# A change to a kernel

A Trainium2 kernel in raw Bass. Each change is traced through the code before it is run; then its result is given, and at the end why.

## The inputs

From the reference program:

~~~python
D_MODEL = 1024
BATCH = 1
SEQ = 256
DEPTH = 2
CHUNK = 64
HEAD_DIM = 64
N_SELF_HEADS = 12
N_DIFF_HEADS = 6
N_MEM_HEADS = 4
N_MEM = 256
SELF_WIDTH = N_SELF_HEADS * HEAD_DIM
MEM_WIDTH = N_MEM_HEADS * HEAD_DIM
IN_WIDTH = 3 * SELF_WIDTH + MEM_WIDTH
LEFT_CHUNKS = 8
BAND = (LEFT_CHUNKS + 1) * CHUNK
REL_CLIP = 128
N_REL = 2 * REL_CLIP + 1
Q_BLOCK = 128
D_FF = 2816
ROPE_THETA = 10000.0
EPS = 1e-6
NEG_INF = -1e30
N_MIXERS = 2
N_A_LAYERS = (DEPTH + 1) // 2
N_B_LAYERS = DEPTH // 2
DEPTH_2 = 1
N_MIXERS_2 = 3
N_LAYERS_A = len(range(0, DEPTH_2, N_MIXERS_2))
N_LAYERS_B = len(range(1, DEPTH_2, N_MIXERS_2))
N_LAYERS_C = len(range(2, DEPTH_2, N_MIXERS_2))
DEEPNORM_ALPHA = (2.0 * DEPTH_2) ** 0.25
DEEPNORM_BETA = (8.0 * DEPTH_2) ** -0.25
LN_EPS = 1e-5
A_HEADS = 8
A_HEAD_DIM = D_MODEL // A_HEADS
MOBA_BLOCK = 256
MOBA_TOPK = 3
MOBA_Q_CHUNK = 16
REL_BUCKETS = 32
REL_MAX_DIST = 128
B_GROUPS = 8
B_WIDTH = 2 * D_MODEL
B_CHUNK = 128
C_HEADS = 4
C_CHUNK = 64
def setup_inputs(seed=0):
    out = dict(first_inputs(seed))
    for name, value in second_inputs(seed + 1).items():
        if name != "x":
            out[name + "_2"] = value
    return out
def setup_inputs(seed=0):
    import zlib
    import numpy as np
    out = dict(_drawn_inputs(seed))
    spreads = {}
    factors = {'mem_norm': 6.696,
     'mem_q_norm': 8.0,
     'mem_k_norm': 8.0,
     'a_q_norm': 4.641,
     'a_k_norm': 6.18,
     'b_q_norm': 2.953,
     'b_k_norm': 2.827,
     'b_lambda_k1': 2.8,
     'b_lambda_k2': 2.752,
     'b_subln': 3.146,
     'moe_b_router_2': 2.833,
     'moe_b_gate_up_2': 8.0,
     'moe_b_down_2': 8.0}
    for name, (base, spread) in spreads.items():
        noise = np.random.default_rng([zlib.crc32(name.encode()), seed]).standard_normal(out[name].shape)
        drawn = base * np.exp(spread * noise) if base else spread * noise
        out[name] = __import__('jax').numpy.asarray(drawn.astype(out[name].dtype))
    for name, factor in factors.items():
        out[name] = (out[name] * factor).astype(out[name].dtype)
    return out
~~~

## The kernel

This version passes the check below. Parts that the changes do not touch are left out, as marked.

~~~python
from contextlib import ExitStack
import math
import numpy as np
import concourse.bass as bass
from concourse import mybir
F32 = mybir.dt.float32
F32R = mybir.dt.float32r
BF16 = mybir.dt.bfloat16
I32 = mybir.dt.int32
ALU = mybir.AluOpType
ACT = mybir.ActivationFunctionType
AX = mybir.AxisListType
P = 128
D = 1024
KT = D // P
TB = 2
S = TB * P
HD = 64
# ... lines 19 to 26 left out
LN_EPS = 1e-5
# ... lines 28 to 39 left out
RAW = 6
# ... lines 41 to 51 left out
SLOTS = 64
ROUNDS = S // SLOTS
# ... lines 54 to 56 left out
RING = 8
# ... lines 58 to 64 left out
def build(nc, a, out):
    with ExitStack() as ctx:
        sem = lambda name: ctx.enter_context(nc.semaphore(name))
        def sb(name, shape, dt=F32, stack=ctx):
            return stack.enter_context(nc.sbuf_tensor("sb_" + name, shape, dt))
# ... lines 70 to 82 left out
        stat = sb("stat", [P, 16])
# ... lines 84 to 99 left out
        ln1_gain = sb("ln1_gain", [P, D])
        turn_by = bt[:, 512:1024].rearrange("p (t b w d) -> p t b w d", t=2, b=TB, w=2)
        row_stats = sb("row_stats", [P, TB, 2, 6])
        mean_var = sb("mean_var", [P, TB, 2])
        late = ExitStack()
        down_bias = sb("down_bias", [N_E, D], stack=late)
        y_hi = sb("y_hi", [P, 512], F32R, late)
        y_lo = sb("y_lo", [P, 512], F32R, late)
        pick = sb("pick", [P, 2, TB, 4 * SLOTS], F32R, late)
        ln1_bias = sb("ln1_bias", [P, D], stack=late)
# ... lines 110 to 161 left out
        xs = sb("xs", [P, 2, 4, KT, SLOTS], stack=moe)
# ... lines 163 to 170 left out
        ps = ctx.enter_context(nc.psum_tensor("ps", [P, 8, 512], F32))
# ... lines 172 to 186 left out
        squared, std_made, rstd_made, normed = sem("squared"), sem("std_made"), sem("rstd_made"), sem("normed")
        eps_made, down_half, out_half, out_added = (
            sem("eps_made"), sem("down_half"), sem("out_half"), sem("out_added"))
# ... lines 190 to 210 left out
        ln_step, ln_var, ln_std, ln_rows = sem("ln_step"), sem("ln_var"), sem("ln_std"), sem("ln_rows")
# ... lines 212 to 224 left out
        folded, pickT_turned, pickT_made = sem("folded"), sem("pickT_turned"), sem("pickT_made")
        gates_made, quad_gates_made, gates_turned, gates_copied, down_bias_loaded, down_bias_added = (
            sem("gates_made"), sem("quad_gates_made"), sem("gates_turned"), sem("gates_copied"), sem("down_bias_loaded"),
# ... lines 228 to 234 stand in the diff
        c_ffn1 = lambda i: i * LAYER_C
        c_kv = lambda i: i * LAYER_C + FFN_C
        c_in = lambda i: c_kv(i) + KV_C
# ... lines 238 to 241 left out
        round_laps = lambda r: (ROUND_C // RING) * r
        step_t = lambda s: 4 + EXPERT_C * s
        used_no = lambda t, laps: MOE_C0 + t + 1 + RING * laps
        loaded_no = lambda t, laps: 16 * (t // RING + 1) + 16 * laps
# ... lines 246 to 254 left out
        def attention_groups(kind):
            groups = []
            if kind != "moba":
                groups = [dict(b=b, nk=TB, qk=[(12 + h // 2, 14 + h // 2, h % 2) for h in range(4)], bias=None,
# ... lines 259 to 262 left out
            if kind == "moba":
                for b in (1, 0):
                    for h0 in (0, 4):
                        groups.append(dict(b=b, nk=b + 1, qk=[(h, 8 + h, None) for h in range(h0, h0 + 4)],
                                           bias=(h0, 4), dv=P, v=("pr", 2 * D + h0 * P), o=h0 * P, n=4, diff=False))
            else:
                for b, h0 in order:
                    qk = [(h // 2, 6 + h // 2, h % 2) for h in range(h0, h0 + 4)]
                    if kind == "rel":
                        groups.append(dict(b=b, nk=b + 1, qk=qk, bias=(h0, 4), dv=HD, v=("pr", 2 * SELF_W + h0 * HD),
                                           o=h0 * HD, n=4, diff=False))
                    else:
                        groups.append(dict(b=b, nk=b + 1, qk=qk, bias=(0, 1), dv=2 * HD, v=("pr", 2 * SELF_W + h0 * HD),
# ... lines 276 to 292 left out
        def _(sp):
            def load_chunk(c, src, laps=0, shape=None):
                if c >= RAW or not isinstance(laps, int):
                    sp.wait_ge(lo_made, LAP * laps + (c - RAW + 1))
                dst = raw[:, c % RAW, :].rearrange("p (a n) -> p a n", a=shape)
                sp.dma_start(dst, src).then_inc(raw_loaded[c % RAW], 16)
# ... lines 299 to 326 left out
            def load_strips(n, dst, h0, heads):
                for h in range(heads):
                    src = bass.AP(ext, (n * 12 + h0 + h) * 512, [[1, P], [1, REL_W]])
                    sp.dma_start(dst[:, h, :], src).then_inc(strip_loaded, 16)
            tok = lambda t: t.rearrange("(b p) d -> p b d", p=P)
            rows = lambda v, n: bass.AP(v.tensor, v.offset, [[0, P], [1, n]])
# ... lines 333 to 339 left out
            def small_loads():
                sp.dma_start(mem, tok(a["mem"][0])).then_inc(mem_loaded, 16)
                for r in range(3):
                    sp.dma_start(qk_flat[32 * r:32 * r + 32, 0:2 * D], a["moe_b_gate_up_2"][0]).then_inc(bias_loaded, 16)
                sp.dma_start(flip[:], a["c_flip"]).then_inc(flip_loaded, 16)
                for n, name in enumerate(("b_lambda_q1", "b_lambda_k1", "b_lambda_q2", "b_lambda_k2", "b_q_norm",
                                          "b_k_norm")):
                    sp.dma_start(bc[:, HD * n:HD * (n + 1)], rows(a[name][0], HD)).then_inc(small_loaded, 16)
                sp.dma_start(bc[:, 384:512], rows(a["b_subln"][0], P)).then_inc(small_loaded, 16)
                sp.dma_start(inv_row[:], rows(a["c_inv_freq"], 32)).then_inc(small_loaded, 16)
# ... lines 350 to 378 left out
            def expert_chunk(part, e, j, t, laps=0):
# ... lines 380 to 384 left out
                if t >= RING or not isinstance(laps, int):
                    sp.wait_ge(chunk_used, used_no(t, laps) - RING)
                dst = slots[t % RING].rearrange("p (a n) -> p a n", a=4 if part == "down" else 2)
                sp.dma_start(dst, src).then_inc(slot_loaded[t % RING], 16)
            def last_loads(laps=0):
# ... lines 390 to 392 left out
                for j in range(2):
                    expert_chunk("down", N_E - 2, j, t + 4 + j, laps)
                expert_chunk("down", N_E - 1, 0, t + 6, laps)
                sp.wait_ge(chunk_used, used_no(t + 7, laps) - RING)
# ... lines 397 to 403 stand in the diff
                    for j in range(2):
                        expert_chunk("down", e, j, step_t(s) + 1 + j, laps)
                for j in range(max(1, first), 4):
                    expert_chunk("gate_up", e + 1, j, step_t(s) + 2 + j, laps)
# ... lines 408 to 412 left out
            sp.dma_start(ln0[:, 0, :], rows(a["ln_g_2"][0, 0], D)).then_inc(moe_loaded, 16)
            sp.dma_start(ln0[:, 1, :], rows(a["ln_b_2"][0, 0], D)).then_inc(moe_loaded, 16)
            sp.dma_start(wr[:], a["moe_w_router_2"][0].rearrange("(k p) e -> p k e", p=P)).then_inc(moe_loaded, 16)
            sp.dma_start(lg_row[:], rows(a["moe_b_router_2"][0], N_E)).then_inc(moe_loaded, 16)
# ... lines 417 to 427 left out
            sp.dma_start(ln1_gain[:], rows(a["ln_g_2"][0, 1], D)).then_inc(ln1_loaded, 16)
            sp.dma_start(ln1_bias[:], rows(a["ln_b_2"][0, 1], D)).then_inc(ln1_loaded, 16)
            step_loads(0, 0, first=2)
            sp.wait_ge(crowd_made, 1)
            more = sp.value_load(crowd_i[0:1, 0:1], min_val=0, max_val=ROUNDS - 1)
# ... lines 433 to 442 left out
                for e in range(N_E - 4, N_E - 2):
                    step_loads(e, e, laps)
                last_loads(laps)
# ... lines 446 to 458 stand in the diff
                src = qk_flat[0:96, t * D:(t + 1) * D]
                part = qk_flat[0:96, 3 * D:3 * D + 512].bitcast(BF16)
                if t == 1:
                    pool.tensor_scalar(src, src, 1.0, None, ALU.add).then_inc(bias_step, 1)
                    n += 1
                    pool.wait_ge(bias_step, n)
                for r in range(3):
                    if r:
                        pool.tensor_tensor(src, src, part, ALU.subtract).then_inc(bias_step, 1)
# ... lines 468 to 472 left out
                    last = pool.tensor_copy(bias_parts[32 * r:32 * r + 32, t * D:(t + 1) * D],
                                            part[32 * r:32 * r + 32, :])
                    if t < 1 or r < 2:
                        last.then_inc(bias_step, 1)
                        n += 1
                        pool.wait_ge(bias_step, n)
            last.then_inc(bias_made, 1)
# ... lines 480 to 496 left out
        def _(sc):
            def cut(c, laps=0):
# ... lines 499 to 501 left out
                sc.activation(w_hi[:, c % CUT, :], raw[:, c % RAW, :], ACT.Copy).then_inc(hi_made, 1)
            def warm(func):
                sc.activation(stat[:, 12:13], stat[:, 14:15], func)
            def norm(n, t, src, ready=None):
                warm(ACT.Sqrt)
                if t:
                    sc.wait_ge(turned, 4 * t)
                for b in range(TB):
                    if ready:
                        sc.wait_ge(*ready[b])
                    sc.activation(nat[:, b, :], src[:, b, :], ACT.Square,
                                  accum_out=stat[:, b:b + 1]).then_inc(squared, 1)
                    sc.wait_ge(squared, TB * n + b + 1)
                    sc.activation(stat[:, 4 + b:5 + b], stat[:, b:b + 1], ACT.Sqrt, bias=stat[:, 14:15],
                                  scale=1.0 / D).then_inc(std_made, 1)
            def turn(t, gain=None, base=0, part=range(4)):
                for q in part:
                    sc.wait_ge(turned, 4 * t + q + 1)
                    if gain is None:
                        sc.activation(xT_hi[:, 2 * q:2 * q + 2, :].rearrange("p a b -> p (a b)"), ps[:, q, :],
                                      ACT.Copy).then_inc(turn_hi, 1)
# ... lines 523 to 527 left out
            def ffn_step(g, c, slot, laps=0):
# ... lines 529 to 531 left out
                sc.activation(a_hi[:, slot, :], act[:, slot, :], ACT.Copy).then_inc(act_hi, 1)
# ... lines 533 to 593 left out
            def moba_keys():
                for t in range(8):
                    sc.wait_ge(qk_turned, 8 * 2 + 4 + t // 2 + 1)
                    sc.activation(qkT[:, 8 + t, :], ps[:, t // 2, (t % 2) * S:(t % 2 + 1) * S],
                                  ACT.Copy).then_inc(k_copied, 1)
            def sub_root(b):
                sc.wait_ge(sub_ms, 2 - b)
                sc.activation(sums[:, b, 0:6], sums[:, b, 0:6], ACT.Sqrt).then_inc(sub_std, 1)
            def attend(u0, groups, later_tiles=None, ending=None):
                turned_out = not groups[-1]["diff"]
                def exps(n):
                    g, u, p = groups[n], u0 + n, (u0 + n) % 2
                    sc.wait_ge(max_made, u + 1)
                    for h in range(4):
                        src = ps[:, 2 * p + h % 2, (h // 2) * S:(h // 2) * S + g["nk"] * P]
                        ins = sc.activation(prob[:, p, h, 0:g["nk"] * P], src, ACT.Exp, bias=soft[:, p, h:h + 1],
                                            accum_out=soft[:, p, 4 + h:5 + h])
                    ins.then_inc(prob_made, 1)
                def output_parts(n):
# ... lines 613 to 615 left out
                    sc.activation(turned_outputs(xT_hi, u, g), src, ACT.Copy).then_inc(o_hi, 1)
                def squares(n):
# ... lines 618 to 622 left out
                    for h in range(2):
                        ins = sc.activation(sq[:, h * P:(h + 1) * P], nat[:, g["b"], (h0 + h) * P:(h0 + h + 1) * P],
                                            ACT.Square, accum_out=sums[:, g["b"], h0 + h:h0 + h + 1])
# ... lines 626 to 629 left out
                def strip_part(h):
                    sc.activation(strip_parts[0][:, h:h + 4, :], strip[:, h:h + 4, :], ACT.Copy).then_inc(strip_hi, 1)
                def remainder():
# ... lines 633 to 638 left out
                    for n in range(len(groups)):
# ... lines 640 to 644 left out
                        sc.activation(probT[:].rearrange("p a b c -> p (a b c)")[:, 0:m],
                                      ps[:, 4:6, :].rearrange("p a b -> p (a b)")[:, 0:m],
                                      ACT.Copy).then_inc(probT_made, 1)
# ... lines 648 to 666 left out
            def first_layer_norm():
                warm(ACT.Sqrt)
                for b in range(TB):
                    sc.wait_ge(ln_var, b + 1)
# ... lines 671 to 680 stand in the diff
                sc.activation(sums[:, :, s0:s0 + 8], sums[:, :, s0:s0 + 8], ACT.Sqrt).then_inc(head_std, 1)
            def lambda_exps():
                sc.wait_ge(lam_step, 4)
# ... lines 684 to 690 left out
            def memory_norm(i):
                sc.wait_ge(mem_loaded, 16 * (i + 1))
                norm(n_of(i, T_MEM), t_of(i, T_MEM), mem)
# ... lines 694 to 700 stand in the diff
                norm(n_of(i, T_FFN1), t_of(i, T_FFN1), x, rows(3) if i else [(x_loaded, 16)] * TB)
                if i == 0:
                    sc.wait_ge(qscale_made, 1)
                    turn(0, gain0[T_FFN1], 0, range(1))
                    sc.wait_ge(raw_loaded[0], 16)
                    sc.activation(w_hi[:, 0, 0:CH // 2], raw[:, 0, 0:CH // 2], ACT.Copy).then_inc(first_hi, 1)
                    turn(0, gain0[T_FFN1], 0, range(1, 2))
                    sc.activation(w_hi[:, 0, CH // 2:CH], raw[:, 0, CH // 2:CH], ACT.Copy).then_inc(hi_made, 1)
# ... lines 709 to 713 left out
                norm(n_of(i, T_MIX), t_of(i, T_MIX), x, rows(4 * i + 1))
# ... lines 715 to 718 left out
                sc.activation(kvm[:], ps[:, 0:2, :], ACT.Copy).then_inc(proj_read, 1)
# ... lines 720 to 722 left out
                def first_root():
                    warm(ACT.Sqrt)
# ... lines 725 to 747 left out
            sc.activation(wr2[:, :, 0, :], wr[:], ACT.Copy).then_inc(wr_cut, 1)
            first_layer_norm()
            turn(t_moe)
            for b in range(TB):
                sc.activation(xn_hi[:, b, :], x[:, b, :], ACT.Copy).then_inc(xn_hi_made, 1)
            sc.wait_ge(logits_done, 1)
            sc.activation(lgT[:], ps[0:2 * N_E, 0, 0:S], ACT.Copy).then_inc(logits_copied, 1)
            sc.wait_ge(shifted, TB)
            sc.activation(share[:], share[:], ACT.Exp).then_inc(route_exp, 1)
            def read_gate(t, laps):
                sc.wait_ge(chunk_used, used_no(t, laps))
                sc.activation(h_rows[:, 0, :], ps[:, 0, :], ACT.Copy).then_inc(gate_read, 1)
            def gate_rows(e, bank=3):
                sc.wait_ge(folded, 2 * e + 1)
                sc.activation(m_sig, ps[:, bank, :], ACT.Sigmoid, scale=SWIGLU_ALPHA).then_inc(m_sig_made, 1)
                sc.activation(m_g, ps[:, bank, :], ACT.Copy).then_inc(m_g_made, 1)
            def turned_picks(e, par):
                sc.wait_ge(pickT_turned, e + 1)
                sc.activation(pickT[:], ps[:, 3, 0:S], ACT.Copy)
                sc.activation(slot_gate[:, par:par + 1], ps[:, 3, S:S + 1], ACT.Copy).then_inc(pickT_made, 1)
            def outputs(e, par, t, laps, bank=2):
                sc.wait_ge(pickT_made, e + 1)
                sc.wait_ge(chunk_used, used_no(t, laps))
                sc.activation(y_hi[:], ps[:, bank, :], ACT.Identity, scale=slot_gate[:, par:par + 1]).then_inc(y_hi_made, 1)
# ... lines 772 to 788 left out
            def first_round():
                for s in range(N_E - 2):
                    step(0, s, 0)
                    if s == BIAS_STEP:
                        sc.wait_ge(gates_turned, 1)
                        sc.activation(lgT[0:N_E, :], ps[0:N_E, 3, 0:S], ACT.Copy).then_inc(gates_copied, 1)
# ... lines 795 to 802 left out
            warm(ACT.Sigmoid)
            sc.wait_ge(crowd_made, 1)
            more = sc.value_load(crowd_i[0:1, 0:1], min_val=0, max_val=ROUNDS - 1)
            first_round()
# ... lines 807 to 813 stand in the diff
                ve.wait_ge(hi_made, c + 1 + LAP * laps)
                ve.tensor_tensor(w_lo[:, c % CUT, :], raw[:, c % RAW, :], w_hi[:, c % CUT, :].bitcast(F32),
                                 ALU.subtract).then_inc(lo_made, 1)
            def norm(n, src):
                for b in range(TB):
                    ve.wait_ge(std_made, TB * n + b + 1)
                    ve.reciprocal(stat[:, 6 + b:7 + b], stat[:, 4 + b:5 + b]).then_inc(rstd_made, 1)
                    ve.wait_ge(rstd_made, TB * n + b + 1)
                    ve.tensor_scalar(nat[:, b, :], src[:, b, :], stat[:, 6 + b:7 + b], None, ALU.mult).then_inc(normed, 1)
            def turn(t, gain=None, base=0, part=range(4)):
                for q in part:
                    ve.wait_ge(turn_hi, 4 * t + q + 1)
                    hi = xT_hi[:, 2 * q:2 * q + 2, :].bitcast(F32)
                    if gain is None:
                        ve.tensor_tensor(xT_lo[:, 2 * q:2 * q + 2, :].rearrange("p a b -> p (a b)"), ps[:, q, :],
                                         hi.rearrange("p a b -> p (a b)"), ALU.subtract).then_inc(turn_lo, 1)
                    else:
                        for k in (2 * q, 2 * q + 1):
                            ins = ve.scalar_tensor_tensor(
                                out=xT_lo[:, k, :], in0=ps[:, base + q, (k % 2) * S:(k % 2 + 1) * S],
                                scalar=gcol[:, gain + k:gain + k + 1], in1=xT_hi[:, k, :].bitcast(F32),
                                op0=ALU.mult, op1=ALU.subtract)
                        ins.then_inc(turn_lo, 1)
            def ffn_step(g, c, slot, laps=0):
# ... lines 838 to 843 left out
                ve.tensor_tensor(a_lo[:, slot, :], act[:, slot, :], a_hi[:, slot, :].bitcast(F32),
                                 ALU.subtract).then_inc(act_lo, 1)
            def ffn_phase(f, c0, others=(), last=None):
# ... lines 847 to 856 left out
                for it, other in enumerate(others):
# ... lines 858 to 864 left out
                for b in range(TB):
                    ve.wait_ge(*((down_half, f + 1), (chunk_used, c0 + FFN_C))[b])
                    if f == 3 and b == 1:
                        for h in range(2):
                            cols = x[:, b, 512 * h:512 * (h + 1)]
                            ve.scalar_tensor_tensor(out=cols, in0=ps[:, 6 + h, :], scalar=0.5, in1=cols, op0=ALU.mult,
                                                    op1=ALU.add).then_inc((x_half, x_updated)[h], 1)
                        continue
                    ve.scalar_tensor_tensor(out=x[:, b, :], in0=ps[:, 4 + 2 * b:6 + 2 * b, :].rearrange("p a b -> p (a b)"),
                                            scalar=0.5, in1=x[:, b, :], op0=ALU.mult, op1=ALU.add).then_inc(x_updated, 1)
            def project(g0, c0, n_groups, add=None, heads_of=None, stats=None, before_heads=None, before_second=None,
                        after_cuts=None, outs_before=0, bank0=4):
                for n in range(n_groups):
# ... lines 878 to 897 left out
                    if n == n_groups - 1:
                        for b in range(TB):
                            ve.wait_ge(*((out_half, outs_before + 1), (chunk_used, c + 2))[b])
                            cols = x[:, b, 512 * n:512 * (n + 1)]
                            ve.scalar_tensor_tensor(out=cols, in0=cols, scalar=add, in1=ps[:, bank + b, :], op0=ALU.mult,
                                                    op1=ALU.add).then_inc((out_added, proj_read)[b], 1)
                            if stats:
                                ve.wait_ge(*((out_added, outs_before + 1), (proj_read, g + 1))[b])
                                ve.bn_stats(row_stats[:, b, n, :], cols).then_inc(stats_made, 1)
# ... lines 907 to 909 left out
                    cols = x[:, :, 512 * n:512 * (n + 1)]
                    ve.scalar_tensor_tensor(out=cols, in0=cols, scalar=add, in1=ps[:, bank:bank + 2, :],
                                            op0=ALU.mult, op1=ALU.add).then_inc(proj_read, 1)
                    if stats:
                        ve.wait_ge(proj_read, g + 1)
                        for b in range(TB):
                            ve.bn_stats(row_stats[:, b, n, :], x[:, b, 512 * n:512 * (n + 1)]).then_inc(stats_made, 1)
# ... lines 917 to 919 left out
            def head_norms(i, n):
# ... lines 921 to 933 left out
                if n == 1:
                    if i == 0:
                        ve.wait_ge(ext_stored, 16)
                    for m, (src, c0, k, s1) in enumerate(spans):
                        rows = src[:, :, c0:c0 + k * HD]
# ... lines 939 to 948 left out
                for src, c0, k, s1 in spans:
                    rows = by_head(src[:, :, c0:c0 + k * HD], k)
# ... lines 951 to 977 left out
            def attend(u0, groups):
# ... lines 979 to 986 left out
                def follow(n):
# ... lines 988 to 991 left out
                    ve.reciprocal(soft[:, p, 8:12], soft[:, p, 4:8]).then_inc(total_read, 1)
                    ve.wait_ge(total_read, u + 1)
                    if turned_out:
                        rows = prob[:, p, :, 0:g["nk"] * P]
                        over = soft[:, p, 8:12].unsqueeze(2).to_broadcast([P, 4, g["nk"] * P])
                        ve.tensor_tensor(rows, rows, over, ALU.mult).then_inc(scaled, 1)
                    if g["diff"]:
# ... lines 999 to 1007 left out
                        for h in range(2):
                            ve.scalar_tensor_tensor(out=prob[:, p, 2 * h, keys], in0=prob[:, p, 2 * h, keys],
                                                    scalar=soft[:, p, 8 + 2 * h:9 + 2 * h], in1=prob[:, p, 2 * h + 1, keys],
                                                    op0=ALU.mult, op1=ALU.subtract).then_inc(mixed, 1)
                def outputs(n):
                    g, u, p = groups[n], u0 + n, (u0 + n) % 2
                    k, dv = g["n"], g["dv"]
                    if turned_out:
                        ve.wait_ge(o_hi, s0 + n + 1)
                        src = ps[:, 6 + p, 0:k * dv].rearrange("p (t q) -> p t q", q=P)
                        ve.tensor_tensor(turned_outputs(xT_lo, u, g), src, turned_outputs(xT_hi, u, g).bitcast(F32),
                                         ALU.subtract).then_inc(o_made, 1)
                        return
                    ve.wait_ge(pv_done, u + 1)
                    dst = nat[:, g["b"], g["o"]:g["o"] + k * dv]
                    src = ps[:, 6 + p, 0:k * dv]
                    if g["diff"]:
                        ve.tensor_copy(dst, src).then_inc(o_made, 1)
# ... lines 1026 to 1034 left out
                def strip_rest(h):
                    ve.wait_ge(strip_hi, h // 4 + 1)
                    ve.tensor_tensor(strip_parts[1][:, h:h + 4, :], strip[:, h:h + 4, :],
                                     strip_parts[0][:, h:h + 4, :].bitcast(F32), ALU.subtract).then_inc(strip_lo, 1)
# ... lines 1039 to 1055 left out
            def sub_norm(b):
                ve.wait_ge(sub_squared, (6, 3)[b])
                ve.tensor_scalar(sums[:, b, 0:6], sums[:, b, 0:6], 1.0 / P, EPS, ALU.mult, ALU.add).then_inc(sub_ms, 1)
                ve.wait_ge(sub_std, 2 - b)
                ve.reciprocal(sums[:, b, 0:6], sums[:, b, 0:6]).then_inc(sub_step, 1)
# ... lines 1061 to 1066 left out
            def first_layer_norm(b):
                def spread(b):
                    ve.wait_ge(stats_made, 3 + b)
                    ve.bn_aggr(mean_var[:, b, :], row_stats[:, b].rearrange("p a b -> p (a b)")).then_inc(first_ln_step, 1)
                    ve.wait_ge(first_ln_step, 2 * b + 1)
                    ve.tensor_scalar(stat[:, 2 + b:3 + b], mean_var[:, b, 1:2], LN_EPS, None, ALU.add).then_inc(ln_var, 1)
                def centre(b):
                    ve.scalar_tensor_tensor(out=x[:, b, :], in0=x[:, b, :], scalar=mean_var[:, b, 0:1],
                                            in1=ln0[:, 0, :], op0=ALU.subtract, op1=ALU.mult).then_inc(first_ln_step, 1)
                def scaled(b):
                    ve.wait_ge(ln_std, b + 1)
                    ve.reciprocal(stat[:, 6 + b:7 + b], stat[:, 4 + b:5 + b]).then_inc(rstd_made, 1)
                    ve.wait_ge(rstd_made, TB * 8 + b + 1)
                    ve.wait_ge(first_ln_step, 2 * b + 2)
                    ve.scalar_tensor_tensor(out=x[:, b, :], in0=x[:, b, :], scalar=stat[:, 6 + b:7 + b],
                                            in1=ln0[:, 1, :], op0=ALU.mult, op1=ALU.add).then_inc(ln_rows, 1)
                spread(b)
                if b:
                    scaled(0)
# ... lines 1086 to 1109 stand in the diff
            for n, (q, k) in enumerate(((64, 66), (65, 67), (68, 69))):
                ve.scalar_tensor_tensor(out=qscale[:, n:n + 1], in0=gcol[:, q:q + 1], scalar=HD ** -0.5,
                                        in1=gcol[:, k:k + 1], op0=ALU.mult, op1=ALU.mult).then_inc(qscale_made, 1)
            ve.wait_ge(qscale_made, 4)
            def lambdas():
                ve.wait_ge(small_loaded, 16 * 9)
                for n in range(2):
# ... lines 1117 to 1119 left out
                    ve.tensor_reduce(lam[:, n:n + 1], ang[:, n, 0:HD], AX.X, ALU.add).then_inc(lam_step, 1)
# ... lines 1121 to 1125 left out
            def turns():
                ve.wait_ge(lam_exp, 1)
                ve.tensor_tensor(lam[:, 4:5], lam[:, 2:3], lam[:, 3:4], ALU.subtract).then_inc(lam_step, 1)
                ve.wait_ge(lam_step, 5)
                ve.tensor_scalar(lam[:, 5:6], lam[:, 4:5], LAMBDA_INIT, None, ALU.add).then_inc(lam_step, 1)
# ... lines 1131 to 1136 left out
            def reduced():
                c1 = 6.28125
                c2 = float(np.float32(np.round((2 * math.pi - c1) * 2 ** 21) / 2 ** 21))
                c3 = 2 * math.pi - c1 - c2
                src = 0
                for c in (c1, c2, c3):
                    step(ve.scalar_tensor_tensor(out=ang[:, 2, :], in0=ang[:, 1, :], scalar=-c, in1=ang[:, src, :],
                                                 op0=ALU.mult, op1=ALU.add))
                    src = 2
                step(ve.tensor_scalar(ang[:, 3, :], ang[:, 2, :], math.pi / 2, None, ALU.add))
                for k in (2, 3):
                    for bound, op, off in ((math.pi, ALU.is_gt, -2 * math.pi), (-math.pi, ALU.is_lt, 2 * math.pi)):
                        step(ve.tensor_scalar(ang[:, 4, :], ang[:, k, :], bound, off, op, ALU.mult))
                        step(ve.tensor_tensor(ang[:, k, :], ang[:, k, :], ang[:, 4, :], ALU.add))
# ... lines 1151 to 1161 left out
            for i in range(2):
                kind = ("rel", "diff")[i]
                norm(n_of(i, T_FFN1), x)
                if i == 0:
                    turn(0, gain0[T_FFN1], 0, range(1))
                    ve.wait_ge(first_hi, 1)
                    ve.tensor_tensor(w_lo[:, 0, 0:CH // 2], raw[:, 0, 0:CH // 2], w_hi[:, 0, 0:CH // 2].bitcast(F32),
                                     ALU.subtract).then_inc(first_lo, 1)
                    turn(0, gain0[T_FFN1], 0, range(1, 2))
                    ve.wait_ge(hi_made, 1)
                    ve.tensor_tensor(w_lo[:, 0, CH // 2:CH], raw[:, 0, CH // 2:CH], w_hi[:, 0, CH // 2:CH].bitcast(F32),
                                     ALU.subtract).then_inc(lo_made, 1)
# ... lines 1174 to 1212 left out
            def router_rest(n):
                if n == 1:
                    ve.wait_ge(moe_loaded, MOE_LOADS)
                    ve.wait_ge(wr_cut, 1)
                    ve.tensor_tensor(wr2[:, :, 1, :], wr[:], wr2[:, :, 0, :].bitcast(F32), ALU.subtract).then_inc(wr_ready, 1)
# ... lines 1218 to 1279 left out
            def outputs(e, par, bank=2):
                ve.wait_ge(y_hi_made, e + 1)
                ve.scalar_tensor_tensor(out=y_lo[:], in0=ps[:, bank, :],
                                        scalar=slot_gate[:, par:par + 1], in1=y_hi[:].bitcast(F32),
                                        op0=ALU.mult, op1=ALU.subtract).then_inc(y_lo_made, 1)
# ... lines 1285 to 1355 left out
            first_step(0)
            ve.wait_ge(crowd_made, 1)
            more = ve.value_load(crowd_i[0:1, 0:1], min_val=0, max_val=ROUNDS - 1)
            first_round()
# ... lines 1360 to 1370 stand in the diff
                pe.matmul(o, l_hi, r_hi, start=start, stop=False)
                pe.matmul(o, l_hi, r_lo, start=False, stop=False)
                return pe.matmul(o, l_lo, r_hi, start=False, stop=stop)
            def keep_busy(n, bank, wide=True):
# ... lines 1375 to 1379 left out
            def turn(src, ready, count, blocks=range(TB), last=TB - 1, base=0, half=None):
                for m, b in enumerate(blocks):
                    if half and b == last:
# ... lines 1383 to 1385 left out
                    for q in range(4):
                        if half and b == last and q == 2:
# ... lines 1388 to 1391 left out
                        if b == last:
# ... lines 1393 to 1396 left out
            def ffn_in(c, bank, laps=0, t=None):
# ... lines 1398 to 1402 left out
                for f in range(2):
                    for k in range(KT):
                        if t is not None and f == 0:
# ... lines 1406 to 1408 left out
                        w = slice(k * 256 + f * P, k * 256 + (f + 1) * P)
# ... lines 1410 to 1412 left out
            def ffn_out(c, slot, g, first=False, last=False, laps=0):
# ... lines 1414 to 1416 left out
                for b, k in [(b, k) for b in range(TB) for k in range(2)]:
                    for h in range(2):
                        l = slice(k * S + b * P, k * S + (b + 1) * P)
# ... lines 1420 to 1505 left out
            def attend(u0, groups, kind, w):
                turned_out, s0 = not groups[-1]["diff"], 8 if u0 == u_moba else 0
                def scores(n):
# ... lines 1509 to 1524 left out
                    for pair in ((0, 1), (2, 3)):
                        for h in pair:
                            qt, kt, half = g["qk"][h]
                            rows = slice(0, P) if half is None else slice(half * HD, (half + 1) * HD)
# ... lines 1529 to 1590 left out
                last = g_in(w) + 5 if w < 2 else g_moba + 6
# ... lines 1592 to 1721 left out
            turn(x, ln_rows, 1, (0,))
            residual(0, 0)
            residual(0, 1)
            turn(x, ln_rows, 2, (1,))
# ... lines 1726 to 1749 left out
            def gather(bank, quad, j):
                for k in range(2):
                    o = ps[:, bank, 4 * SLOTS * k:4 * SLOTS * (k + 1)]
                    for b in range(TB):
                        w = slice(2 * j * P + k, 2 * (j + 1) * P, 2)
                        slots = pick[:, quad % 2, b, :]
# ... lines 1756 to 1768 stand in the diff
                for h in range(2):
                    pe.matmul(ps[halves[h], bank, :], sel[:, (s // 4) % 2, s % 4, :],
                              bias_parts[:, col + 512 * h:col + 512 * (h + 1)], start=True, stop=False)
            def gate_up_rows(left, t, j, laps):
                pe.wait_ge(slot_loaded[t % RING], loaded_no(t, laps))
                for k in range(2):
                    for bank in range(2):
                        for h in range(2):
                            w = slots[t % RING][:, k * CH + bank * D + h * 512:k * CH + bank * D + (h + 1) * 512]
# ... lines 1778 to 1782 left out
            def down_rows(t, j, laps, halved=None, own=own, bank=2):
                if halved is None:
                    pe.wait_ge(slot_loaded[t % RING], loaded_no(t, laps))
                else:
# ... lines 1787 to 1792 stand in the diff
                        ins = pe.matmul(ps[halves[h], bank, :], own(4 * j + k), w, start=j == 0 and k == 0, stop=j == 1 and k == 3)
                ins.then_inc(chunk_used, 1)
            def turn_rows(part, bank):
# ... lines 1796 to 1811 left out
            def first_step(r):
                laps, n, left = round_laps(r), N_E * r, lambda i: xs[:, 0, 0, i, :]
                pe.wait_ge(sel_made, QUADS * r + 1)
                bias(0, 0, 0)
                bias(1, D, 0)
# ... lines 1817 to 1843 left out
            def step(base, base4, s, laps, down_bias_here=False):
# ... lines 1845 to 1855 left out
                bias(0, 0, s + 1)
                bias(1, D, s + 1)
# ... lines 1858 to 1874 left out
                pe.wait_ge(y_lo_made, e + 1)
                scatter()
            def last_two(r):
                e, s, t, laps = N_E * r + N_E - 2, N_E - 2, step_t(N_E - 2), round_laps(r)
                left = lambda i: xs[:, ((s + 1) // 4) % 2, (s + 1) % 4, i, :]
# ... lines 1880 to 1884 left out
                bias(0, 0, s + 1)
                bias(1, D, s + 1)
# ... lines 1887 to 1898 left out
                turn_rows(1, 1)
                down_rows(t + 5, 1, laps)
                pe.wait_ge(m_act_made, e + 2)
                down_rows(t + 6, 0, laps, own=last_own, bank=0)
# ... lines 1903 to 1910 stand in the diff
                last_two(0)
            def another_round(r):
                first_step(r)
                with pe.Fori(0, N_E // 8 - 1) as it:
# ... lines 1915 to 1920 left out
            more = pe.value_load(crowd_i[0:1, 0:1], min_val=0, max_val=ROUNDS - 1)
            first_round()
            with pe.If(more > 0):
                with pe.Fori(1, more + 1) as r:
# ... lines 1925 to 1968 left out
~~~

## The check

Each version is built for the chip and then run in the instruction-level simulator with its race detector on. The run must end, and the outputs must be finite and agree with the reference within bounds. A version can fail by a data race, a semaphore race, a deadlock, NaN or inf, wrong values, a read of memory that it has not written, or a refusal by the build. The simulator fills memory that was never written with NaN and refuses most reads of bytes that still belong to an earlier tile.

## Change 1, to the kernel above

~~~diff
--- before.py
+++ after.py
@@ -228,7 +228,8 @@
             sem("down_bias_added"))
         y_hi_made, y_lo_made, last_scattered, ln1_loaded, first_rows = (
             sem("y_hi_made"), sem("y_lo_made"), sem("last_scattered"), sem("ln1_loaded"), sem("first_rows"))
-        out_stored = sem("out_stored")
+        out_stored, third_row = sem("out_stored"), sem("third_row")
+        last_sum, last_mean = sem("last_sum"), sem("last_mean")
         sel_made, xs_made, scattered = sem("sel_made"), sem("xs_made"), sem("scattered")
         slot_loaded = [sem(f"slot_loaded{k}") for k in range(RING)]
         block = ctx.enter_context(nc.Block())
@@ -397,7 +398,8 @@
                 src = a["moe_w_down_2"][0][N_E - 1, 512:1024, :].rearrange("(p k) n -> p k n", k=4)
                 dst = slots[(t + 7) % RING].rearrange("p (a n) -> p a n", a=4)
                 sp.dma_start(dst[:, 0:2, :], src[:, 0:2, :]).then_inc(first_rows, 16)
-                sp.dma_start(dst[:, 2:4, :], src[:, 2:4, :]).then_inc(slot_loaded[(t + 7) % RING], 16)
+                sp.dma_start(dst[:, 2:3, :], src[:, 2:3, :]).then_inc(third_row, 16)
+                sp.dma_start(dst[:, 3:4, :], src[:, 3:4, :]).then_inc(slot_loaded[(t + 7) % RING], 16)
             def step_loads(e, s, laps=0, first=0):
                 if first == 0:
                     expert_chunk("gate_up", e + 1, 0, step_t(s), laps)
@@ -446,13 +448,14 @@
             with sp.If(more > 0):
                 with sp.Fori(1, more + 1) as r:
                     more_loads(r)
-            for b in range(TB):
-                sp.wait_ge(ln_rows, TB + b + 1)
-                sp.dma_start(out[0, b * P:(b + 1) * P, :], x[:, b, :]).then_inc(out_stored, 16)
-            sp.wait_ge(out_stored, 16 * TB)
+            for n, (b, c0, c1) in enumerate(((0, 0, D), (1, 0, 512), (1, 512, D))):
+                sp.wait_ge(ln_rows, TB + n + 1)
+                sp.dma_start(out[0, b * P:(b + 1) * P, c0:c1], x[:, b, c0:c1]).then_inc(out_stored, 16)
+            sp.wait_ge(out_stored, 16 * 3)
         @block.gpsimd
         def _(pool):
             pool.memset(stat[:, 12:15], EPS).then_inc(eps_made, 1)
+            pool.memset(stat[:, 15:16], LN_EPS).then_inc(eps_made, 1)
             pool.wait_ge(bias_loaded, 16 * 3)
             n = 0
             for t in range(2):
@@ -671,10 +674,19 @@
                     sc.activation(stat[:, 4 + b:5 + b], stat[:, 2 + b:3 + b], ACT.Sqrt).then_inc(ln_std, 1)
                 sc.wait_ge(ln_std, TB)
                 warm(ACT.Exp)
-            def last_layer_norm():
+            def last_layer_norm(more):
                 warm(ACT.Sqrt)
+                rows, unread = ps[:, 6:8, :].rearrange("p a b -> p (a b)"), xs[:, 0, 0:2].rearrange("p e k s -> p (e k s)")
+                sc.wait_ge(last_scattered, 4 * more + 4)
+                sc.activation(unread, rows, ACT.Identity, accum_out=stat[:, 8:9]).then_inc(last_sum, 1)
                 sc.wait_ge(ln_var, TB + 1)
-                sc.activation(stat[:, 4:6], stat[:, 2:4], ACT.Sqrt).then_inc(ln_std, 1)
+                sc.activation(stat[:, 4:5], stat[:, 2:3], ACT.Sqrt).then_inc(ln_std, 1)
+                sc.wait_ge(last_sum, 1)
+                sc.activation(stat[:, 9:10], stat[:, 8:9], ACT.Copy, scale=-1.0 / D).then_inc(last_mean, 1)
+                sc.wait_ge(last_mean, 1)
+                sc.activation(unread, rows, ACT.Square, bias=stat[:, 9:10], accum_out=stat[:, 10:11]).then_inc(last_sum, 1)
+                sc.wait_ge(last_sum, 2)
+                sc.activation(stat[:, 5:6], stat[:, 10:11], ACT.Sqrt, bias=stat[:, 15:16], scale=1.0 / D).then_inc(ln_std, 1)
             def head_roots(i, n):
                 s0 = head_sums(n)
                 sc.wait_ge(head_ms, 4 * i + n)
@@ -694,7 +706,7 @@
                 if i == 0:
                     sc.wait_ge(flip_loaded, 16)
                     sc.activation(flip_r[:], flip[:], ACT.Copy).then_inc(flip_cut, 1)
-            sc.wait_ge(eps_made, 1)
+            sc.wait_ge(eps_made, 2)
             for i in range(2):
                 kind = ("rel", "diff")[i]
                 rows = lambda n: [(x_updated, n + b) for b in range(TB)]
@@ -807,7 +819,7 @@
             with sc.If(more > 0):
                 with sc.Fori(1, more + 1) as r:
                     another_round(r)
-            last_layer_norm()
+            last_layer_norm(more)
         @block.vector
         def _(ve):
             def cut(c, laps=0):
@@ -1086,24 +1098,35 @@
                 centre(b)
                 if b:
                     scaled(1)
-            def last_layer_norm():
+            def last_layer_norm(more):
+                rows = lambda b: ps[:, 4 + 2 * b:6 + 2 * b, :].rearrange("p a b -> p (a b)")
+                def root(b):
+                    ve.wait_ge(ln_std, TB + b + 1)
+                    ve.reciprocal(stat[:, 6 + b:7 + b], stat[:, 4 + b:5 + b]).then_inc(rstd_made, 1)
+                    ve.wait_ge(rstd_made, TB * 9 + b + 1)
+                for h in range(2):
+                    ve.wait_ge(last_scattered, 4 * more + (h + 1))
+                    ve.bn_stats(row_stats[:, 0, h, :], ps[:, 4 + h, :]).then_inc(ln_step, 1)
+                ve.wait_ge(ln_step, 2)
+                ve.bn_aggr(mean_var[:, 0, :], row_stats[:, 0].rearrange("p a b -> p (a b)")).then_inc(ln_step, 1)
+                ve.wait_ge(ln_step, 3)
+                ve.tensor_scalar(stat[:, 2:3], mean_var[:, 0, 1:2], LN_EPS, None, ALU.add).then_inc(ln_var, 1)
+                ve.wait_ge(ln1_loaded, 16 * 2)
+                ve.scalar_tensor_tensor(out=x[:, 0, :], in0=rows(0), scalar=mean_var[:, 0, 0:1], in1=ln1_gain[:],
+                                        op0=ALU.subtract, op1=ALU.mult).then_inc(ln_step, 1)
+                root(0)
                 ve.wait_ge(ln_step, 4)
-                for b in range(TB):
-                    ve.bn_aggr(mean_var[:, b, :], row_stats[:, b].rearrange("p a b -> p (a b)")).then_inc(ln_step, 1)
-                ve.wait_ge(ln_step, 4 + TB)
-                ve.tensor_scalar(stat[:, 2:4], mean_var[:, :, 1], LN_EPS, None, ALU.add).then_inc(ln_var, 1)
-                ve.wait_ge(ln1_loaded, 16 * 2)
-                for b in range(TB):
-                    src = ps[:, 4 + 2 * b:6 + 2 * b, :].rearrange("p a b -> p (a b)")
-                    ve.scalar_tensor_tensor(out=x[:, b, :], in0=src, scalar=mean_var[:, b, 0:1],
-                                            in1=ln1_gain[:], op0=ALU.subtract, op1=ALU.mult).then_inc(ln_step, 1)
-                    if b == 0:
-                        ve.wait_ge(ln_std, TB + 1)
-                        ve.reciprocal(stat[:, 6:8], stat[:, 4:6]).then_inc(rstd_made, 1)
-                        ve.wait_ge(rstd_made, TB * 9 + 1)
-                    ve.wait_ge(ln_step, 4 + TB + b + 1)
-                    ve.scalar_tensor_tensor(out=x[:, b, :], in0=x[:, b, :], scalar=stat[:, 6 + b:7 + b],
-                                            in1=ln1_bias[:], op0=ALU.mult, op1=ALU.add).then_inc(ln_rows, 1)
+                ve.scalar_tensor_tensor(out=x[:, 0, :], in0=x[:, 0, :], scalar=stat[:, 6:7], in1=ln1_bias[:],
+                                        op0=ALU.mult, op1=ALU.add).then_inc(ln_rows, 1)
+                ve.wait_ge(last_mean, 1)
+                ve.scalar_tensor_tensor(out=x[:, 1, :], in0=rows(1), scalar=stat[:, 9:10], in1=ln1_gain[:],
+                                        op0=ALU.add, op1=ALU.mult).then_inc(ln_step, 1)
+                root(1)
+                ve.wait_ge(ln_step, 5)
+                for h in range(2):
+                    cols = slice(512 * h, 512 * (h + 1))
+                    ve.scalar_tensor_tensor(out=x[:, 1, cols], in0=x[:, 1, cols], scalar=stat[:, 7:8], in1=ln1_bias[:, cols],
+                                            op0=ALU.mult, op1=ALU.add).then_inc(ln_rows, 1)
             ve.wait_ge(gcol_turned, 1)
             ve.tensor_copy(gcol[:, 0:70], ps[:, 0, 0:70]).then_inc(qscale_made, 1)
             ve.wait_ge(qscale_made, 1)
@@ -1360,11 +1383,7 @@
             with ve.If(more > 0):
                 with ve.Fori(1, more + 1) as r:
                     another_round(r)
-            for b in range(TB):
-                for h in range(2):
-                    ve.wait_ge(last_scattered, 4 * more + (2 * b + h + 1))
-                    ve.bn_stats(row_stats[:, b, h, :], ps[:, 4 + 2 * b + h, :]).then_inc(ln_step, 1)
-            last_layer_norm()
+            last_layer_norm(more)
         @block.tensor
         def _(pe):
             def three(o, l_hi, l_lo, r_hi, r_lo, start, stop):
@@ -1756,13 +1775,15 @@
                         pe.matmul(o, xn_hi[:, b, w], slots, start=b == 0, stop=False)
                         ins = pe.matmul(o, xn_lo[:, b, w], slots, start=False, stop=b == 1)
                 ins.then_inc(gathered, 1)
-            def scatter(last=False):
+            def scatter(last=None):
                 for y in (y_hi, y_lo):
+                    if last is not None:
+                        pe.wait_ge((y_lo_made, y_hi_made)[y is y_hi], last)
                     for b in range(TB):
                         for h in range(2):
                             ins = pe.matmul(ps[:, 4 + 2 * b + h, :], pickT[halves[h], b * P:(b + 1) * P], y[halves[h], :],
                                             start=False, stop=False, skip_group_check=True)
-                            if last and y is y_lo:
+                            if last is not None and y is y_lo:
                                 ins.then_inc(last_scattered, 1)
                 return ins
             def bias(bank, col, s):
@@ -1787,6 +1808,8 @@
                     pe.wait_ge(first_rows, halved)
                 for k in range(4):
                     if halved is not None and k == 2:
+                        pe.wait_ge(third_row, halved)
+                    if halved is not None and k == 3:
                         pe.wait_ge(slot_loaded[t % RING], loaded_no(t, laps))
                     for h in range(2):
                         w = slots[t % RING][:, k * D + h * 512:k * D + (h + 1) * 512]
@@ -1903,8 +1926,7 @@
                 pe.wait_ge(y_lo_made, e + 1)
                 scatter().then_inc(scattered, 1)
                 down_rows(t + 7, 1, laps, 16 * (r + 1), last_own, 0)
-                pe.wait_ge(y_lo_made, e + 2)
-                scatter(last=True)
+                scatter(last=e + 2)
             def first_round():
                 for s in range(N_E - 2):
                     step(0, 0, s, 0, s == BIAS_STEP)
~~~

### Trace

1. Hunks in order.
- H1: new semaphores `third_row`, `last_sum`, `last_mean`.
- H2: the load of rows 2:4 of the last slot splits into row 2 (`third_row`) and row 3 (`slot_loaded`).
- H3: output stores become three DMAs, waiting `ln_rows` 3, 4, 5; final wait 48. Pool memsets `stat[:, 15:16]` to `LN_EPS`, a second `eps_made` increment.
- H4: ScalarE `last_layer_norm(more)` computes block 1 statistics from PSUM banks 6:8, dumps into `xs[:, 0, 0:2]`, uses `stat` columns 5, 8, 9, 10, 15.
- H5: `eps_made` wait goes from 1 to 2. H6: call passes `more`.
- H7: VectorE `last_layer_norm(more)` rewritten; banks 4 to 7, `row_stats`, `mean_var`, `ln_step`, `rstd_made`, `ln_rows`.
- H8: the four `bn_stats` outside the function are removed.
- H9: `scatter(last)` waits inside the `y` loop. H10: `down_rows` waits `third_row` at k=2, `slot_loaded` at k=3. H11: `scatter(last=e + 2)`.

2. Split load (H2, H10). Each `last_loads` call adds 16 to `first_rows`, `third_row` and `slot_loaded[(t+7)%8]`. PE waits `halved = 16*(r+1)`: 16 in round 0, 32 in round 1, 64 in round 3. k=0,1 read columns 0:2048 (`first_rows`), k=2 reads 2048:3072 (`third_row`), k=3 reads 3072:4096 (`slot_loaded`, total unchanged). Can two DMAs be in flight on `third_row`? The next round's DMA follows `sp.wait_ge(chunk_used, used_no(t + 7, laps) - RING)`, a count PE reaches only after passing the previous round's `third_row` wait. One in flight at a time.

3. `eps_made` (H3, H5). Both memsets increment; ScalarE waits for the total 2, which needs both, so columns 12:16 are written before any `warm` or the bias read of column 15. Could another engine wait `eps_made >= 1` and now be met ambiguously? No such wait is printed; left-out lines cannot be checked. The columns 12:15 and 15:16 are disjoint.

4. `scatter` waits (H9, H11). `(y_lo_made, y_hi_made)[y is y_hi]`: for `y_hi` the index is True = 1, giving `y_hi_made`; for `y_lo`, `y_lo_made`. Value e+2 matches the removed wait, and VectorE `outputs` turns `y_hi_made >= e+1` into `y_lo_made`, so the two counts agree. Is `pickT` still ordered? ScalarE `outputs` waits `pickT_made >= e + 1` before the activation that increments `y_hi_made`, so PE's wait covers it. The `y_hi` matmuls now write banks 4 to 7 while VectorE reads bank 0 or 2 for `y_lo`: different banks, and `y_hi` is only read by both.

5. `last_scattered`. Increments come on the `y_lo` matmuls in order banks 4, 5, 6, 7, four per round. With more=0 VectorE waits 1, 2 and ScalarE 4; with more=3, 13, 14 and 16. The Trainium skill, "TensorE: Matmul & The Clock Gate", states matmuls complete in program order, so count 2 means banks 4 and 5 are final, count 4 means all. VectorE's `bn_stats` on bank 4 beside PE's write of bank 5 is a different bank.

6. Banks 6 and 7, two readers. The Trainium skill, "PSUM — Partial Sum Buffer", warns that two different engines on one bank and quadrant at once collide, reads against reads included, so every pair needs ordering.
- ScalarE read A: `Identity` over `rows`, increments `last_sum` to 1.
- ScalarE mean: waits `last_sum >= 1`, writes `stat[:, 9:10]`, increments `last_mean` to 1.
- ScalarE read B: `sc.wait_ge(last_mean, 1)` then `Square` over `rows` = `ps[:, 6:8, :]`.
- VectorE read C: `ve.wait_ge(last_mean, 1)` then `scalar_tensor_tensor(out=x[:, 1, :], in0=rows(1), ...)`, with `rows(1)` = `ps[:, 6:8, :]`, all 128 partitions.
A before C: ordered through `last_sum` and `last_mean`. B against C: both are released by the same increment of `last_mean`. Does an earlier VectorE wait order C after B? The waits before C in `last_layer_norm` are `last_scattered`, `ln_step`, `ln1_loaded`, `ln_std >= 3`, `rstd_made >= 19`. `ln_std` 3 comes from the Sqrt of `stat[:, 2:3]`, issued before B. The count that follows B, `ln_std >= 4`, is waited in `root(1)`, after C. Does ScalarE wait for C before B? It waits on no `ln_step`. B and C are unordered accesses by two engines to banks 6 and 7: a bank conflict. In the old code only VectorE read these banks here.

7. The dump `unread`. `xs[:, 0, 0:2]` is [128, 2, 8, 64], contiguous, 1024 fp32, matching 1024 PSUM columns. Earlier PE reads of `xs` precede the last scatter in program order, so `last_scattered` covers them. A and B both write it, ordered via `last_sum`, `last_mean`. Is `xs` still allocated, being on stack `moe`? The closing of that stack is left out. Nobody reads the dump.

8. `stat` columns. 8 is written by A, read after `last_sum >= 1`; 9 after `last_mean`; 10 written by B, read after `last_sum >= 2`. Column 5 is read by `root(1)` after `ln_std >= 4`. Other users of columns 8 to 10 would be in left-out lines. `warm` touches 12 and 14 only.

9. Counts. `ln_std`: 2 from the first layer norm, then 3, 4. `rstd_made`: first layer norm ends at 18 (`TB*8+b+1`), one more `norm` is not implied: the old wait was 19 after one reciprocal, so 18 before; new waits 19 and 20 fit two reciprocals. `ln_step`: two `bn_stats` (2), `bn_aggr` (3), centre 0 (4), centre 1 (5); waits 2, 3, 4, 5 match. `ln_rows`: 2, then 3 for block 0, 4 and 5 for the halves of block 1; SP waits 3, 4, 5, each store reading only the columns just written. `out_stored` is waited at its full 48. Any cycle? ScalarE needs `ln_var >= 3`, which VectorE gives without waiting on ScalarE; VectorE then needs `ln_std` 3, `last_mean`, `ln_std` 4 in ScalarE's order. No deadlock.

10. Values and legality. Column 9 holds −mean; `Square` with that bias sums (x−mean)²; Sqrt(sum/D + `LN_EPS`) is the deviation; `op0=ALU.add` centres. Correct. `Copy` carries an immediate scale and no pointer bias. C has one PSUM tensor input. Whether `accum_out` starts afresh for `Identity`: the Trainium skill does not say beyond adding into the accumulator; B and A are not adjacent, and no fault follows from the printed lines.

11. Weighing. Counts, arithmetic and shapes close. The one fault shown is step 6: ScalarE's `Square` and VectorE's centring both read PSUM banks 6 and 7 after the same `last_mean` increment, with nothing between them, on every schedule lacking an ordering edge. The doubt is whether a read against a read is reported; by the PSUM rule it is a collision. The forecast is a data race as a PSUM bank conflict.

Verdict before the run: it fails with a data race (chance of passing: 22 in 100).

### Result

The version failed with a data race.

~~~text
PsumBankConflict: PSUM bank conflict (core 0): DVE READ(ps) and the earlier Activation READ(ps) both use PSUM bank 6, partitions 0-31, and nothing orders them: the earlier instruction is Activation instruction #798 and engine DVE is only synchronized with Activation instructions through #797.
Prior Instruction I-3208 : ACT Activation wait:S[last_mean]>=1 out=[dt.float32@sb_xs_set:[[4096, 128], [1, 1024]], dt.float32@sb_stat_set+10:[[16, 128], [1, 1]]] in=[dt.float32@ps_set+3072:[[4096, 128], [1, 1024]], dt.float32@sb_stat_set+9:[[16, 128], [1, 1]], 1, 0] func=ActivationFunctionType.Square  update:S[last_sum]++1
Current Instruction I-5444 : DVE TensorScalarPtr wait:S[last_mean]>=1 out=[dt.float32@sb_x_set+1024:[[2048, 128], [1, 1024]]] in=[dt.float32@ps_set+3072:[[4096, 128], [1, 1024]], dt.float32@sb_stat_set+9:[[16, 128], [1, 1]], dt.float32@sb_ln1_gain_set:[[1024, 128], [1, 1024]]] op0=AluOpType.add reverse0=False op1=AluOpType.mult reverse1=False apply_transpose=False is_tensor_scalar_addr=False is_scalar_tensor_tensor=True is_tensor_tensor_scan=False negate_second_output=False  update:S[ln_step]++1
~~~

## Trying a fix

Step 6 found this: Activation #798, I-3208, is its read B, the `Square`, and I-5444 is its read C. Both wait `last_mean` >= 1, so DVE is synchronized only through #797 when C reads bank 6. C must wait for B's own increment, `last_sum` 2.

~~~diff
--- before.py
+++ after.py
@@ -1119,5 +1119,5 @@
                 ve.scalar_tensor_tensor(out=x[:, 0, :], in0=x[:, 0, :], scalar=stat[:, 6:7], in1=ln1_bias[:],
                                         op0=ALU.mult, op1=ALU.add).then_inc(ln_rows, 1)
-                ve.wait_ge(last_mean, 1)
+                ve.wait_ge(last_sum, 2)
                 ve.scalar_tensor_tensor(out=x[:, 1, :], in0=rows(1), scalar=stat[:, 9:10], in1=ln1_gain[:],
                                         op0=ALU.add, op1=ALU.mult).then_inc(ln_step, 1)
~~~

`last_sum` reaches 2 only when `Square` completes, and `Square` itself waits on `last_mean`, so one wait orders both the bank reads and column 9. ScalarE reaches both increments without waiting for block 1's centring, so no cycle arises, and no third increment of `last_sum` exists. The remaining risk is a second fault hidden behind this one, such as a left-out user of `stat` columns 8 to 10 or of `xs`; the printed orders make that unlikely. Chance of passing: 88 in 100.

The patched version passed the check.

The run confirms that waiting for `last_sum` 2 cures the reported fault; the patched version was not run on a chip. It gives up only the overlap of ScalarE's `Square` with VectorE's centring of block 1, which is the overlap that collides. Both ways of computing the statistics stay. The "must" in the try is too strict: a wait for `ln_std` 4 before the centring, or a `Square` that waits for `ln_step` 5, would also order the two reads. The forecast's "unlikely" for other users of `stat` columns 8 to 10 or `xs` was a guess at left-out lines.

## Why change 1 failed

The deciding rule is the PSUM page's, cited in step 6: two engines on one bank and quadrant need an order between them, reads against reads included. Before the change the last layer norm read banks 6 and 7 from VectorE alone, so no two reading engines had to be ordered there.

A run on a chip would be harmed whenever the two reads overlap in time: that page reports error status 1004 and mostly wrong data for colliding readers. How far they overlap in this kernel was not measured.

The trace in hindsight. Step 6 decided the case by naming the pair of reads. The result settles step 11's doubt: a read against a read is reported.

Steps 2, 3, 7 and 8 rested partly on left-out lines: the pacing of `third_row`, other waits on `eps_made`, the lifetime of `xs`, and other users of `stat` columns 8 to 10. Step 9 inferred `rstd_made` at 18 from the old wait of 19, which the printed `TB * 8 + b + 1` bears out, and step 10 left `accum_out` open. The patched version keeps all those lines unchanged and passed, so the check finds no fault in them; their behaviour on a chip is not run.

To carry over. When a change lets a second engine access a PSUM bank and quadrant, check that one engine's access waits, directly or through a chain of waits, for the other's to complete. An increment that only releases both does not order them, and two reads need the order as well.
